# A change to a kernel

A Trainium2 kernel in raw Bass. Each change is traced through the code before it is run; then its result is given, and at the end why.

## The inputs

From the reference program:

~~~python
D_MODEL = 1024
BATCH = 1
SEQ = 512
DEPTH = 1
GRID_W = 64
CTX_LEN = 256
EPS = 1e-6
NA_HEADS = 8
HEAD_DIM = 64
NA_WIDTH = NA_HEADS * HEAD_DIM
NA_ROWS = 8
NA_COLS = 16
ROPE_THETA = 10000.0
SSD_HEADS = 8
SSD_HEAD_DIM = 64
SSD_WIDTH = SSD_HEADS * SSD_HEAD_DIM
SSD_GROUPS = 2
SSD_STATE = 128
SSD_CONV = 3
SSD_CHUNK = 128
GN = SSD_GROUPS * SSD_STATE
XBC_WIDTH = SSD_WIDTH + 2 * GN
MIX_WIDTH = NA_WIDTH + SSD_WIDTH
IN_WIDTH = 3 * NA_WIDTH + SSD_WIDTH + XBC_WIDTH + 2 * SSD_HEADS
D_FF = 2816
FFN_CONV = 3
N_MIXERS = 2
ATT_Q_HEADS = 16
ATT_KV_HEADS = 4
ATT_GROUP = ATT_Q_HEADS // ATT_KV_HEADS
ATT_HEAD_DIM = 64
WINDOW = 128
ATT_BLOCK = 128
REL_BUCKETS = 32
REL_MAX_DIST = 128
RET_HEADS = 4
RET_QK_DIM = D_MODEL // RET_HEADS
RET_V_DIM = 2 * RET_QK_DIM
RET_CHUNK = 128
ROPE_BASE = 10000.0
FFN_HIDDEN = -(-8 * D_MODEL // (3 * 256)) * 256
_drawn_inputs = setup_inputs
def setup_inputs(seed=0):
    out = dict(first_inputs(seed))
    for name, value in second_inputs(seed + 1).items():
        if name != "x":
            out[name + "_2"] = value
    return out
def setup_inputs(seed=0):
    import zlib
    import numpy as np
    out = dict(_drawn_inputs(seed))
    spreads = {}
    factors = {'ctx': 17.372,
     'rpb': 7.085,
     'ssd_conv_b': 8.0,
     'ssd_d': 8.0,
     'ffn_conv_b': 8.0,
     'att_sink_2': 8.0,
     'mix_norm_pre_2': 4.493,
     'mix_norm_post_2': 3.291,
     'ffn_norm_pre_2': 3.019,
     'ffn_norm_post_2': 4.415,
     'c_ctx': 5.075}
    for name, (base, spread) in spreads.items():
        noise = np.random.default_rng([zlib.crc32(name.encode()), seed]).standard_normal(out[name].shape)
        drawn = base * np.exp(spread * noise) if base else spread * noise
        out[name] = __import__('jax').numpy.asarray(drawn.astype(out[name].dtype))
    for name, factor in factors.items():
        out[name] = (out[name] * factor).astype(out[name].dtype)
    return out
~~~

## The kernel

This version passes the check below. Parts that the changes do not touch are left out, as marked.

~~~python
from contextlib import ExitStack
import concourse.bass as bass
import numpy as np
from concourse import mybir
ALU = mybir.AluOpType
ACT = mybir.ActivationFunctionType
F32 = mybir.dt.float32
F32R = mybir.dt.float32r
AX_X = mybir.AxisListType.X
P = 128
D = 1024
DC = D // P
S = 512
CTX = 256
ROWS = 8
# ... lines 16 to 18 left out
HEADS = 8
# ... lines 20 to 24 left out
BLK = 2048
# ... lines 26 to 37 left out
for _n, _w in [("norm1", 8), ("norm2", 8), ("final", 8), ("mixpre", 8), ("mixpost", 8), ("ffnpre", 8),
               ("ffnpost", 8), ("ssdnorm", 4), ("conv", 32), ("d", 4), ("fconv", 4 * FC), ("adab", 48),
               ("adab2", 48), ("cvec", 16), ("c2", 8), ("sink", 16), ("dtb", 16), ("alog", 16), ("relb", 16)]:
    PCOL[_n] = (_at, _w)
# ... lines 42 to 48 stand in the diff
ARENA = 28672
A_HCTX, A_ACC1, A_VT, A_VCT, A_XSCT, A_BCT = 0, 2048, 6144, 8192, 9216, 10240
A_KT, A_KCT, A_X, A_XST, A_BT, A_CT, A_COS, A_SIN, A_TMP = 10752, 12800, 13824, 17920, 19968, 20992, 22016, 22528, 23040
# ... lines 52 to 58 stand in the diff
A_OVER = 8192
A_ASIDE = {57: 0, 58: 4096, 90: 8192, 91: 12288}
class Chain:
# ... lines 62 to 67 left out
    def loop(self, i, per):
        self.turn, self.per, self.at = i * per, per, self.n
# ... lines 70 to 72 left out
def build(nc, T):
    es = ExitStack()
    with es:
# ... lines 76 to 79 left out
        ps = [es.enter_context(nc.psum_tensor(f"bank{i}", [P, 512], F32)) for i in range(8)]
# ... lines 81 to 91 left out
        ysq_buf = sb("y_squares", [P, S])
        wdt_hl = sb("w_dt_parts", [P, DC * 32], F32R)
        with nc.sbuf_tensor("arena", [P, ARENA], F32) as arena:
            pass
        sb("arena_start", [P, A_OVER])
        over = sb("arena_rounded", [P, 16384], F32R)
        sb("arena_end", [P, ARENA - A_OVER - 16384])
        def view(tensor, at, *dims):
            v = tensor[:, at:at + int(np.prod(dims))]
            if len(dims) == 2:
                return v.rearrange("p (a b) -> p a b", b=dims[1])
            if len(dims) == 3:
                return v.rearrange("p (a b c) -> p a b c", b=dims[1], c=dims[2])
            return v
        def view4(tensor, at, a, b, c):
            return tensor[:, at:at + a * b * c].rearrange("p (a b c) -> p a b c", b=b, c=c)
        def A(at, *dims):
            return view(arena, at, *dims)
        def par_(name, rows=P):
            return par[0:rows, PCOL[name][0]:PCOL[name][0] + PCOL[name][1]]
        def con_(name):
            return con[:, CCOL[name][0]:CCOL[name][0] + CCOL[name][1]]
        ident, trif, trib, ones = con_("ident"), con_("trif"), con_("trib"), con_("ones")
# ... lines 115 to 124 left out
        neg_a = small[:, 368:384]
        neg_sink, sink_in, ctx_top = view(small, 256, 16), view(small, 272, 16), view(small, 288, 16)
        dtok = view(small, 520, 6, 32)
        cscol = view(small, 712, 2, 48)
        tmp48 = view(small, 808, 2, 48)
        wend = view(small, 904, 2, 48)
# ... lines 131 to 159 left out
        add_left, add_right, x_left, x_right, x_bias, x_root, x_inv, xn_left, xn_right = map(sem, (
            "add_left", "add_right", "x_left", "x_right", "x_bias", "x_root", "x_inv", "xn_left", "xn_right"))
        at1 = {n: sem(f"att1_{n}") for n in ("scores", "top", "nmax", "probs", "rinv", "norm", "ptr", "pt", "pv", "ohi", "olo")}
# ... lines 163 to 169 stand in the diff
        row_slot = [ada[:, 0:BLK], ada[:, BLK:], A(A_ACC1, BLK), A(A_ACC1 + BLK, BLK)]
        X, XR, HC = A(A_X, DC, S), A(A_XR, DC, S), A(A_HCTX, DC, CTX)
        row1, row2 = A(A_ROW1, 1024), A(A_ROW2, 1024)
        HID = A(A_HID, FC, S)
        q1, kT, kcT, vcT = A(A_QT, 4, S), A(A_KT, 4, S), A(A_KCT, 4, CTX), A(A_VCT, 4, CTX)
        xsT, xscT, bT, bcT, cT, zT = (A(A_XST, 4, S), A(A_XSCT, 4, CTX), A(A_BT, 2, S), A(A_BCT, 2, CTX),
                                      A(A_CT, 2, S), A(A_ZT, 4, S))
        vkey, vctx, xtok, btok = A(A_VKEY, 8, 512), A(A_VCTX, 2, 512), A(A_XTOK, 6, 512), A(A_BTOK, 6, 256)
        cosT, sinT, tmp = A(A_COS, S), A(A_SIN, S), A(A_TMP, 4, 512)
        bias_tab = [ada[:, 0:BLK], ada[:, BLK:], A(A_BIAS2, BLK)]
        bias_w = [v.rearrange("p (r h c) -> p r h c", h=NA_HEADS, r=8) for v in bias_tab]
        dtraw, dt_col = arena[0:32, A_DTRAW:A_DTRAW + S + CTX], [view(ysq_buf, 96 * k, 6, 16) for k in range(4)]
# ... lines 182 to 185 left out
        def high_aside(act, b):
            act.wait_ge(raw_in[b % 2], 16 * (b // 2 + 1))
            nc.scalar.activation(aside[b][0], w_raw[b % 2][:], ACT.Copy).then_inc(hi_done, 1)
        def low_aside(pool, b):
            pool.wait_ge(hi_done, b + 1)
            for q in range(4):
                part = slice(q * 512, q * 512 + 512)
# ... lines 193 to 203 left out
        def high(act, b, off=0, used=None):
# ... lines 205 to 207 left out
            nc.scalar.activation(w_hi[b % 2][:], w_raw[b % 2][:], ACT.Copy).then_inc(hi_done, 1)
        def low(pool, b, off=0, used=None):
# ... lines 210 to 212 left out
            for q in range(4):
                part = slice(q * 512, q * 512 + 512)
                last = nc.gpsimd.tensor_tensor(w_lo[b % 2][:, part], w_raw[b % 2][:, part], w_hi[b % 2][:, part], ALU.subtract)
            last.then_inc(lo_done, 1)
        def chunk_products(b, ft, bank, k, first=0, final=DC - 1):
            hi, lo = (w[b % 2][:, :].rearrange("p (f k n) -> p f k n", f=2, k=DC) for w in (w_hi, w_lo))
# ... lines 219 to 242 left out
        def down_products(pe, b, off, gslot, bank_free=None):
            pe.wait_ge(lo_done, b + 1 + off)
            hi, lo = (w[b % 2][:, :].rearrange("p (k f n) -> p k f n", k=2, f=DC) for w in (w_hi, w_lo))
# ... lines 246 to 264 left out
        def row_product(w, slot, k, t, h, start, stop):
            part, cols = slice(t * P, t * P + P), slice(512 * h, 512 * h + 512)
# ... lines 267 to 304 left out
        def mean(pe, r, buf, bank, n=S):
# ... lines 306 to 308 left out
                last = nc.tensor.matmul(ps[bank][:, t:t + 1], s[:, t * P:(t + 1) * P], con_("mean")[:, 0:1], start=True, stop=True)
# ... lines 310 to 313 left out
                nc.tensor.matmul(ps[bank][:, t:t + 1], buf[:, 2, t * P:(t + 1) * P], con_("mean")[:, 0:1], start=t == 0, stop=False)
# ... lines 315 to 317 left out
                last = nc.tensor.matmul(ps[bank][:, t:t + 1], buf[:, 1, t * P:(t + 1) * P], con_("mean")[:, 0:1], start=False, stop=t == 3)
# ... lines 319 to 323 left out
        def root(act, r, bank, n=S, eps="eps"):
# ... lines 325 to 351 left out
        def normalise(dve, link, m, src, xn, hb, bank, gain, shift, aside=None):
# ... lines 353 to 398 left out
        NG = 16
        SCORE1, TURN1, WEIGH1 = (4, 5, 6, 0), (1, 2), (7, 3)
        prob1, pt1 = [A(at, 512) for at in A_PROB], [A(at, 4, 256) for at in A_PT]
        def attention1_pe(pe, turns):
# ... lines 403 to 417 left out
            def turn(G, odd):
# ... lines 419 to 424 left out
                for kb in range(4):
                    part = slice(kb * 128, (kb + 1) * 128)
                    last = nc.tensor.transpose(ps[TURN1[u % 2]][:, part], prob1[u % 4][:, part], ident)
                last.then_inc(s["ptr"], 1)
            def weigh(G):
# ... lines 430 to 435 left out
                for kb in range(4):
                    for odd in range(2):
                        head, half = slice(128 * j + 64 * odd, 128 * j + 64 * odd + 64), slice(128 * odd, 128 * odd + 128)
# ... lines 439 to 450 left out
        def out1(G):
            j, t = G // 4, G % 4
            hi, lo = (h[:, j:j + 1, :].rearrange("p a (r t c) -> p (a t) r c", r=ROWS, t=4)[:, t] for h in (h_hi, h_lo))
            return hi, lo, ps[WEIGH1[G % 2]][:, 0:128].rearrange("p (r c) -> p r c", r=ROWS)
        def attention1_act(act, turns):
# ... lines 456 to 463 left out
            def copy(G, odd):
# ... lines 465 to 470 left out
                nc.scalar.activation(pt1[G % 2][:, :, 128 * odd:128 * odd + 128],
                                     ps[TURN1[u % 2]][:, :].rearrange("p (k q) -> p k q", k=4), ACT.Copy).then_inc(s["pt"], 1)
            def out_high(G):
                act.wait_ge(s["pv"], G + 1)
                hi, lo, src = out1(G)
                nc.scalar.activation(hi, src, ACT.Copy).then_inc(s["ohi"], 1)
# ... lines 477 to 488 left out
        def attention1_dve(dve, turns):
            s = at1
            def top(G, odd):
                j, t, u = G // 4, G % 4, 2 * G + odd
                local = ps[SCORE1[u % 4]][:, 0:256].rearrange("p (r c) -> p r c", r=ROWS)
                col = slice(u % 16, u % 16 + 1)
                dve.wait_ge(s["scores"], u + 1)
                nc.vector.tensor_reduce(ctx_top[:, col], ps[SCORE1[u % 4]][:, 256:512], AX_X, ALU.min).then_inc(s["top"], 1)
                dve.wait_ge(s["top"], u + 1)
                nc.vector.tensor_tensor_reduce(out=local, in0=local, in1=bias_w[VARIANT[t]][:, :, 2 * j + odd, :], scale=-1.0,
                                               scalar=ctx_top[:, col], op0=ALU.add, op1=ALU.min,
                                               accum_out=neg_max[:, col]).then_inc(s["nmax"], 1)
# ... lines 501 to 504 left out
            def out_low(G):
                dve.wait_ge(s["ohi"], G + 1)
                hi, lo, src = out1(G)
                nc.vector.tensor_tensor(lo, src, hi, ALU.subtract).then_inc(s["olo"], 1)
            for G in turns:
# ... lines 510 to 517 left out
                if G in (7, 9, 11, 13):
# ... lines 519 to 522 left out
                        dve.wait_ge(lo_done, B_OUT + 1)
                    part = slice(q * 512, q * 512 + 512)
                    last = nc.vector.tensor_tensor(w_lo[1][:, part], w_raw[1][:, part], w_hi[1][:, part], ALU.subtract)
                    if q == 3:
# ... lines 527 to 532 stand in the diff
                pool.wait_ge(s["rinv"], u // 2 + 1)
                nc.gpsimd.tensor_scalar(prob1[u % 4], prob1[u % 4], row_inv[:, u % 16:u % 16 + 1], 1.0,
                                        ALU.mult, ALU.mult).then_inc(s["norm"], 1)
                if u in (9, 13, 17, 21):
# ... lines 537 to 540 left out
                    part = slice(q * 512, q * 512 + 512)
                    last = nc.gpsimd.tensor_tensor(w_lo[0][:, part], w_raw[0][:, part], w_hi[0][:, part], ALU.subtract)
                    if q == 3:
                        last.then_inc(lo_done, 1)
        NG = 16
# ... lines 546 to 550 left out
        def span2(G):
            g, t = G // 4, G % 4
            lo, hi = max(t - 1, 0), min(t + 1, 3) + 1
# ... lines 554 to 559 left out
        def attention2_pe(pe, ahead):
            s = at2
            def scores(G, hq):
                g, t, lo, hi = span2(G)
# ... lines 564 to 570 left out
            def turn(G, hq):
                g, t, lo, hi = span2(G)
# ... lines 573 to 577 left out
                for kb in range(hi - lo):
                    part = slice(kb * 128, (kb + 1) * 128)
                    last = nc.tensor.transpose(ps[hq][:, part], prob2[:, (4 * G + hq) % 8, part], ident)
                last.then_inc(s["ptr"], 1)
            def weigh(G):
                g, t, lo, hi = span2(G)
# ... lines 584 to 621 left out
        def pair_of(G, pair):
            at = 4 * (G % 4) + 2 * pair
            return slice(at, at + 2)
        def attention2_act(act, ahead):
            s = at2
            def exp(G, hq):
                g, t, lo, hi = span2(G)
# ... lines 629 to 635 left out
            def copy(G, hq):
                g, t, lo, hi = span2(G)
# ... lines 638 to 682 left out
        def attention2_dve(dve, link, ahead):
# ... lines 684 to 686 left out
            def top(G, hq):
                g, t, lo, hi = span2(G)
# ... lines 689 to 709 left out
            def copy(G):
                g, t, lo, hi = span2(G)
# ... lines 712 to 751 left out
        def attention2_pool(pool):
            s = at2
            for G in range(NG):
                g, t, lo, hi = span2(G)
                for hq in range(4):
                    if hq % 2 == 0:
                        pool.wait_ge(s["rinv"], 2 * G + hq // 2 + 1)
                    u, w = 4 * G + hq, 128 * (hi - lo)
                    nc.gpsimd.tensor_scalar(prob2[:, u % 8, 0:w], prob2[:, u % 8, 0:w], row_inv[:, u % 16:u % 16 + 1], 1.0,
                                            ALU.mult, ALU.mult).then_inc(s["norm"], 1)
                if G in (8, 9, 10, 11):
                    if G == 8:
                        pool.wait_ge(hi_done, B_O + 2)
                    part = slice((G - 8) * 512, (G - 8) * 512 + 512)
                    last = nc.gpsimd.tensor_tensor(w_lo[0][:, part], w_raw[0][:, part], w_hi[0][:, part], ALU.subtract)
                    if G == 11:
                        last.then_inc(lo_done, 1)
        hin = A(A_HIN, 8, 512)
# ... lines 770 to 778 stand in the diff
        AFTER = [[None, 0, 1, 2, 3], [None, 3, 2, 1, 0]]
        tri = [trif, trib]
        def heads(v):
            return v.rearrange("p (h q) -> p h q", h=8)
        def groups(v):
            return v.rearrange("p (g e) i -> p g e i", g=2)
        def chunk_of(v, c):
            return v[:, :, c * 128:(c + 1) * 128]
        def ssd_pool():
            pool = nc.gpsimd
            pool.wait_ge(sd["wend"], 3)
            for n in range(10):
                d, c = n % 2, ORDER[n % 2][n // 2]
                if n >= 2:
                    pool.wait_ge(sd["st"], n - 1)
                w = wend[:, d, c * 8:(c + 1) * 8].unsqueeze(2).to_broadcast([P, 8, 64])
# ... lines 795 to 807 stand in the diff
                    y_gate(pool, c - 1)
            y_gate(pool, 3)
        def y_gate(pool, c):
            pool.wait_ge(sd["yf"], c + 1)
            nc.gpsimd.tensor_tensor(chunk_of(xsT, c), chunk_of(xsT, c), chunk_of(zT, c), ALU.mult).then_inc(sd["yz"], 1)
        def ssd_pe(pe):
# ... lines 814 to 822 left out
            def sums(c):
                if c:
                    pe.wait_ge(sd["cb"], 2 * c)
                for g in range(2):
                    last = nc.tensor.matmul(ps[0][:, g * 128:(g + 1) * 128], chunk_of(bT, c)[:, g], chunk_of(cT, c)[:, g],
# ... lines 828 to 852 stand in the diff
                    pe.wait_ge(sd["cbf"], 2 * c + d + 1)
                    for h in range(HEADS):
                        out, cols = head_out(h)
                        last = nc.tensor.matmul(out, x_dt[u][:, cols], decay[u][:, h, :], start=False, stop=d == 1 and h >= 6)
                last.then_inc(sd["y"], 1)
            def y_mean(c):
                pe.wait_ge(sd["sq"], c + 1)
                for f in range(4):
# ... lines 861 to 879 stand in the diff
            outputs(3)
            y_mean(2)
            lead_half(2)
            y_mean(3)
            lead_half(3)
        def y_spread(pe):
            pe.wait_ge(sd["root"], 2)
            for t in range(4):
# ... lines 888 to 908 stand in the diff
            y_squares(act, 2)
            y_squares(act, 3)
            act.wait_ge(sd["mean"], 4)
            nc.scalar.activation(y_root, ps[7][:, 0:4], ACT.Sqrt, bias=con_("eps")).then_inc(sd["root"], 1)
            for hp in range(4):
                act.wait_ge(sd["yn"], hp + 1)
                nc.scalar.activation(h_hi[:, 4 + hp, :], xsT[:, hp, :], ACT.Copy).then_inc(sd["hi"], 1)
        def y_squares(act, c):
            act.wait_ge(sd["yz"], c + 1)
            if c:
                act.wait_ge(sd["mean"], c)
            nc.scalar.activation(y_sq, chunk_of(xsT, c), ACT.Square).then_inc(sd["sq"], 1)
        def ssd_dve(dve, link):
            for n in range(10):
                d, k, c = n % 2, n // 2, ORDER[n % 2][n // 2]
                new = state0[:, d, :] if k == 0 else hin[:, 4 * d + AFTER[d][k], :]
                if k:
                    old = state0[:, d, :] if k == 1 else hin[:, 4 * d + AFTER[d][k - 1], :]
                    dec = cdec[:, c * 16 + 8 * d:c * 16 + 8 * d + 8].unsqueeze(2).to_broadcast([P, 8, 64])
                    dve.wait_ge(sd["stf"], n - 1)
                    link(nc.vector.tensor_tensor(heads(new), heads(old), dec, ALU.mult))
                dve.wait_ge(sd["st"], n + 1)
                if k:
                    nc.vector.tensor_tensor(new, new, ps[5 + d][:, :], ALU.add).then_inc(sd["stf"], 1)
# ... lines 933 to 957 stand in the diff
                cb = cbm[c % 2][:, 2 * d:2 * d + 2, :].unsqueeze(2).to_broadcast([P, 2, 4, 128])
                nc.vector.tensor_tensor(groups(decay[n % 4]), groups(decay[n % 4]), cb, ALU.mult).then_inc(sd["cbf"], 1)
            def y_out(c):
                dve.wait_ge(sd["y"], c + 1)
                for f in range(4):
                    dst = xsT[:, f, c * 128:(c + 1) * 128]
# ... lines 964 to 980 stand in the diff
            dve.wait_ge(sd["root"], 3)
            for hp in range(5):
                if hp < 4:
                    nc.vector.scalar_tensor_tensor(out=xsT[:, hp, :], in0=xsT[:, hp, :], scalar=par_("ssdnorm")[:, hp:hp + 1],
                                                   in1=ps[7][:, :], op0=ALU.mult, op1=ALU.mult).then_inc(sd["yn"], 1)
                if hp:
                    dve.wait_ge(sd["hi"], hp)
                    nc.vector.tensor_tensor(h_lo[:, 3 + hp, :], xsT[:, hp - 1, :], h_hi[:, 3 + hp, :], ALU.subtract)\
                        .then_inc(sd["lo"], 1)
        @block.sync
        def _(sp):
# ... lines 992 to 1007 left out
            sp.dma_start(arena[:, A_COS:A_COS + 1024], T["cs"]).then_inc(cs_in, 16)
# ... lines 1009 to 1123 left out
        def _(pe):
# ... lines 1125 to 1146 left out
            def ctx_product(n, off=0):
                hi, lo = (w[(n // 2) % 2][:, :].rearrange("p (f k n) -> p f k n", f=2, k=DC) for w in (w_hi, w_lo))
# ... lines 1149 to 1209 left out
            def turn_dt():
                pe.wait_ge(dt_act, 1)
                pe.wait_ge(ctx_free, N_CTX)
                for c in range(6):
                    last = nc.tensor.matmul(ps[4][:, 16 * c:16 * c + 16], dtraw[:, c * 128:(c + 1) * 128], con_("sumtwo")[0:32, :], start=True, stop=True)
                last.then_inc(sd["tr"], 1)
            def dt_sums():
                pe.wait_ge(sd["tok"], 1)
# ... lines 1218 to 1223 stand in the diff
                    turn_group(k)
                if n == 15:
                    dt_products()
# ... lines 1227 to 1232 left out
            pe.wait_ge(sd["wend"], 2)
# ... lines 1234 to 1315 left out
                last = nc.tensor.matmul(ps[4][:, 4 + t:5 + t], SQF[:, 2, t * P:(t + 1) * P], con_("mean")[:, 0:1], start=True, stop=True)
# ... lines 1317 to 1339 left out
            for j in range(4):
                pe.wait_ge(xrt_out, (5, 6, 8, 8)[j])
                for f in range(4):
                    at = 4 * (j % 2) + f
# ... lines 1344 to 1445 left out
        def _(act):
# ... lines 1447 to 1472 left out
            for c in range(DC):
                nc.scalar.activation(hc_hi[:, c, :], HC[:, c, :], ACT.Identity, bias=mod1[:, c, 1:2], scale=gain1[:, c, 1:2]).then_inc(hctx_high, 1)
                act.wait_ge(hctx_high, 2 * c + 1)
                nc.scalar.activation(HC[:, c, :], HC[:, c, :], ACT.Identity, bias=mod1[:, c, 1:2],
                                     scale=gain1[:, c, 1:2]).then_inc(hctx_high, 1)
            taps = 0
            for n, (kind, j) in enumerate(KINDS):
# ... lines 1480 to 1486 left out
                if kind in ("xs", "b", "c"):
# ... lines 1488 to 1491 left out
                    for dst, src, buf, made, summed in todo:
# ... lines 1493 to 1496 left out
                        nc.scalar.activation(buf, src, ACT.Identity, bias=conv[:, 3, m:m + 1],
                                             scale=conv[:, 1, m:m + 1]).then_inc(tap_done, 1)
# ... lines 1499 to 1507 left out
                if kind == "z" and j == 0:
                    act.wait_ge(dt_done, 1)
                    nc.scalar.activation(dtraw[:, 0:S], ps[6][0:32, :], ACT.Copy)
                    nc.scalar.activation(dtraw[:, S:], ps[7][0:32, 0:CTX], ACT.Copy).then_inc(dt_act, 1)
                if kind == "z" and j == 1:
                    nc.scalar.activation(neg_a, par_("alog"), ACT.Exp).then_inc(dt_act, 1)
                    act.wait_ge(dt_dve, 1)
                    nc.scalar.activation(dt_col[1], dt_col[1], ACT.Exp).then_inc(dt_act, 1)
# ... lines 1516 to 1523 left out
                if kind == "q":
# ... lines 1525 to 1527 left out
                    for q in range(4):
                        to, of = slice(32 * q, 32 * q + 32), slice(32 * (q ^ 1), 32 * (q ^ 1) + 32)
                        last = nc.scalar.activation(tmp[to, 2 + j % 2, :], ps[n % 4][of, :], ACT.Copy)
                    last.then_inc(rot_done, 1)
                for k in TR_AFTER.get(n, ()):
# ... lines 1533 to 1535 left out
                    nc.scalar.activation(TR[k][1], ps[6 + k % 2][:, :], ACT.Copy).then_inc(tr_out, 1)
                if n % 2 and n < 23:
                    high(act, n // 2 + 2)
                if 5 <= n < 8:
                    load_ada(act, T["ada1"][2 * n + 2], 2 * n + 2)
# ... lines 1541 to 1546 stand in the diff
            attention1_act(act, range(2, 4))
            high(act, B_OUT + 1)
            attention1_act(act, range(4, NG + 2))
            ssd_act(act)
            def gate(b0, f0, conv_taps, u, i=0):
# ... lines 1552 to 1554 left out
                if conv_taps:
                    j = 2 * i + u
                    nc.scalar.activation(buf, bank[:, :], ACT.Identity, bias=fconv[:, 3, bass.ds(j, 1)],
                                         scale=fconv[:, 1, bass.ds(j, 1)]).then_inc(tap_done, 1)
# ... lines 1559 to 1563 left out
            def glu(b0, f0, conv_taps, n):
# ... lines 1565 to 1568 left out
                for t in range(2):
                    act.wait_ge(low_chunks_read, n)
                    nc.scalar.activation(h_hi[:, 2 * t:2 * t + 2, :], HID[:, 2 * t:2 * t + 2, :], ACT.Copy).then_inc(g_hi, 1)
                gate(b0, f0, conv_taps, 21)
            def hidden_high(chunk, slot):
                nc.scalar.activation(h_hi[:, slot:slot + 2, :], HID[:, chunk, :], ACT.Copy).then_inc(g_hi, 1)
# ... lines 1575 to 1680 left out
            def y_statistic(q, t):
# ... lines 1682 to 1688 left out
                nc.scalar.activation(y_inverse[:, t:t + 1], y_part[:, 2 * t + 1:2 * t + 2], ACT.Sqrt, bias=y_mean[:, t:t + 1],
                                     scale=1.0 / D).then_inc(o_root, 1)
            def x_statistic(t):
# ... lines 1692 to 1695 left out
                nc.scalar.activation(x_inverse[:, t:t + 1], x_part[:, 2 * t:2 * t + 1], ACT.Sqrt, bias=x_mean[:, t:t + 1],
                                     scale=1.0 / D).then_inc(x_root, 1)
# ... lines 1698 to 1724 left out
        def _(dve):
            link = Chain(dve, dve_ch)
            def add_ada1(c):
                s = c % 2
                dve.wait_ge(ada_in[s], 16 * (c // 2 - 3))
                for f in range(2):
                    at, src = 2 * (c - 8) + f, ada[:, s * BLK + f * D:s * BLK + (f + 1) * D]
# ... lines 1732 to 1765 left out
            for c in range(DC):
                dve.wait_ge(aff_done, c + 1)
                nc.vector.tensor_tensor(h_lo[:, c, :], HB1[:, c % 2, :], h_hi[:, c, :], ALU.subtract).then_inc(h_low, 1)
                if c == 1:
                    dve.wait_ge(scale_out, 2)
                    nc.vector.tensor_tensor(HC, HC, ps[5][:, 0:CTX].unsqueeze(1).to_broadcast([P, DC, CTX]), ALU.mult).then_inc(hctx_scaled, 1)
# ... lines 1772 to 1775 left out
            for c in range(0, DC, 2):
                dve.wait_ge(hctx_high, 2 * c + 4)
                nc.vector.tensor_tensor(hc_lo[:, c:c + 2, :], HC[:, c:c + 2, :], hc_hi[:, c:c + 2, :], ALU.subtract).then_inc(hctx_low, 1)
            dve.wait_ge(wdt_h, 1)
            nc.vector.tensor_tensor(wdt_parts[:, :, 16:32], wdt[:].rearrange("p (k n) -> p k n", k=DC), wdt_parts[:, :, 0:16], ALU.subtract).then_inc(wdt_ready, 1)
            dve.wait_ge(con2_in, 16)
            dve.wait_ge(cs_in, 16)
            def rope(src, dst, scale, turned=None):
# ... lines 1784 to 1786 left out
                if turned is None:
# ... lines 1788 to 1792 left out
                    nc.vector.tensor_tensor(dst, tmp[:, 0, :], tmp[:, 1, :], ALU.add).then_inc(tile_free, 1)
# ... lines 1794 to 1797 left out
                nc.vector.tensor_tensor(dst.rearrange("p (t r c) -> p r t c", t=4, r=ROWS), one, two, ALU.add).then_inc(tile_free, 1)
            def dt_step(j):
                r = dt_col
                if j == 0:
# ... lines 1802 to 1806 left out
                    nc.vector.tensor_scalar(r[2], r[1], 1.0, None, ALU.add).then_inc(dt_dve, 1)
                    dve.wait_ge(dt_dve, 2)
                    link(nc.vector.tensor_scalar(r[3], r[2], -1.0, None, ALU.add))
                    nc.vector.tensor_tensor(r[1], r[1], r[3], ALU.subtract).then_inc(dt_dve, 1)
                elif j == 1:
                    dve.wait_ge(dt_dve, 3)
                    dve.wait_ge(dt_act, 4)
                    link(nc.vector.tensor_scalar(neg_a, neg_a, -1.0, None, ALU.mult))
                    link(nc.vector.reciprocal(r[2], r[2]))
# ... lines 1816 to 1825 stand in the diff
                        last = nc.vector.tensor_tensor(tmp48[:, d, :].rearrange("p (c h) -> p c h", c=6), tot[:, d],
                                                       cscol[:, d, :].rearrange("p (c h) -> p c h", c=6), ALU.subtract)
                    last.then_inc(sd["col"], 1)
            taps = 0
            for n, (kind, j) in enumerate(KINDS):
# ... lines 1831 to 1859 left out
                if n == 3:
                    dve.wait_ge(brow_done, 1)
                    nc.vector.tensor_tensor(brow, ps[7][0:16, :], negrow, ALU.add).then_inc(brow_sb, 1)
# ... lines 1863 to 1871 left out
                if n == 20:
                    dve.wait_ge(sd["wend"], 2)
# ... lines 1874 to 1876 left out
                    last.then_inc(sd["wend"], 1)
# ... lines 1878 to 1880 left out
            dve.wait_ge(sd["wend"], 3)
# ... lines 1882 to 1986 left out
            def add_row(q, t, post):
# ... lines 1988 to 1995 left out
                for h in range(2):
                    half = slice(512 * h, 512 * h + 512)
# ... lines 1998 to 2000 left out
                nc.vector.tensor_tensor(XRT[:, t, 512:D], XRT[:, t, 512:D], turn_sum[:, t % 2, 512:D], ALU.add).then_inc(add_right, 1)
            def right_square(t):
                dve.wait_ge(add_right, t + 1)
                right = XRT[:, t, 512:D]
                nc.vector.tensor_tensor_reduce(out=turn_sum[:, t % 2, 512:D], in0=right, in1=right, scale=1.0, scalar=0.0, op0=ALU.mult,
                                               op1=ALU.add, accum_out=x_part[:, 2 * t + 1:2 * t + 2]).then_inc(x_right, 1)
                dve.wait_ge(x_right, t + 1)
                nc.vector.tensor_scalar(x_mean[:, t:t + 1], x_part[:, 2 * t + 1:2 * t + 2], 1.0 / D, EPS, ALU.mult, ALU.add).then_inc(x_bias, 1)
# ... lines 2009 to 2021 left out
            for c in range(DC):
                dve.wait_ge(aff_done, 24 + c + 1)
                nc.vector.tensor_tensor(h_lo[:, c, :], HB2[:, c % 2, :], h_hi[:, c, :], ALU.subtract).then_inc(h_low, 1)
# ... lines 2025 to 2044 left out
def t5_bucket(rel):
# ... lines 2046 to 2048 left out
    nf = np.maximum(n, 1).astype(np.float32)
    ratio = np.log(nf / np.float32(exact)) / np.float32(np.log(MAX_DIST / exact))
    large = np.minimum(exact + (ratio * np.float32(nb - exact)).astype(np.int32), nb - 1)
    return np.where(rel > 0, nb, 0) + np.where(n < exact, n, large)
def constants():
    i = np.arange(P)
    f32 = np.float32
    trif = (i[:, None] <= i[None, :]).astype(f32)
# ... lines 2057 to 2063 stand in the diff
        start = np.clip(qc - NA_COLS // 2, 0, 64 - NA_COLS)
        kc = KEY_COL[t] + np.arange(32)
        window[VARIANT[t]] = (kc[None] >= start[:, None]) & (kc[None] < start[:, None] + NA_COLS)
    tok = np.arange(S)
    freqs = f32(10000.0) ** (-np.arange(16, dtype=f32) / f32(16))
    ang = np.concatenate([(tok // 64).astype(f32)[:, None] * freqs, (tok % 64).astype(f32)[:, None] * freqs], axis=1)
    cos, sin = np.cos(ang).T.astype(f32), np.sin(ang).T.astype(f32)
    cs = np.concatenate([np.tile(cos, (4, 1)), np.concatenate([-sin, sin, -sin, sin])], axis=1)
    rel = np.arange(512) - 255
# ... lines 2073 to 2077 left out
def kernel(**inputs):
# ... lines 2079 to 2081 left out
    def cols(v):
# ... lines 2083 to 2122 left out
    for name, v in p.items():
        at, n = PCOL[name]
# ... lines 2125 to 2128 left out
    con, inside, cs, con2 = constants()
# ... lines 2130 to 2144 left out
~~~

## The check

Each version is built for the chip and then run in the instruction-level simulator with its race detector on. The run must end, and the outputs must be finite and agree with the reference within bounds. A version can fail by a data race, a semaphore race, a deadlock, NaN or inf, wrong values, a read of memory that it has not written, or a refusal by the build. The simulator fills memory that was never written with NaN and refuses most reads of bytes that still belong to an earlier tile.

## Change 1, to the kernel above

~~~diff
--- before.py
+++ after.py
@@ -42,7 +42,8 @@
     _at += _w
 NPAR = _at
 CCOL, _at = {}, 0
-for _n, _w in [("ident", 128), ("trif", 128), ("trib", 128), ("ones", 128), ("mean", 128), ("mean512", 128), ("eps", 1), ("epseps", 1), ("sumtwo", 16)]:
+for _n, _w in [("ident", 128), ("trif", 128), ("trib", 128), ("ones", 128), ("mean", 128), ("mean512", 128), ("eps", 1), ("epseps", 1), ("sumtwo", 16),
+               ("rowhead", 8), ("rowlow", 1), ("rowchunk", 4)]:
     CCOL[_n] = (_at, _w)
     _at += _w
 NCON = _at
@@ -52,7 +53,7 @@
 A_QT, A_BIAS2, A_ZT, A_CON2, A_HCH = 13824, 15872, 25088, 17920, 13824
 A_VCTX, A_VKEY, A_DTRAW, A_XTOK, A_BTOK, A_ROW1 = 0, 2048, 1024, 6144, 27136, 27136
 A_PROB, A_PT = [9216, 9728, 10240, 1024], [23552, 22016]
-A_HIN, A_XW, A_STATE, A_XDT, A_CS, A_CB, A_E = 2048, [23040, 24576], 1024, 0, 10240, 14336, 22016
+A_HIN, A_XW, A_STATE, A_XDT, A_CS, A_CB, A_ROWS, A_ROWSEL = 2048, [23040, 24576], 1024, 0, 10240, 14336, 15360, 17408
 A_XR, A_HID, A_ROW2, A_T, A_SQ = 0, 4096, 15360, 21504, 23552
 A2_PT, A2_BIAS, A2_Q, A2_K, A2_PROB = 2048, 5120, 8192, 16384, 20480
 A_PROW, A_TURN, A_XN, A_JUNK, A_XRT = 0, 2048, 16384, 20480, 24576
@@ -163,7 +164,7 @@
         at2 = {n: sem(f"att2_{n}") for n in ("scores", "nmax", "probs", "sinkin", "sinke", "rinv", "norm",
                                               "ptr", "pt_act", "pt_dve", "pv", "ohi", "olo")}
         sd = {n: sem(f"ssd_{n}") for n in ("tr", "tok", "cs", "col", "wend", "xw", "st", "stf", "cb", "cbf", "bc",
-                                           "diff", "dmin", "dexp", "e", "bcf", "m", "y", "yf", "yz", "sq", "mean", "root", "yn", "hi", "lo")}
+                                           "diff", "dmin", "dexp", "z", "t", "m", "y", "yf", "yz", "sq", "mean", "root", "yn", "hi", "lo")}
         brow_dram = nc.dram_tensor("bias_rows", (16, 512), F32, kind="Internal").ap()
         copies_dram = nc.dram_tensor("bias_copies", (16, P, 512), F32, kind="Internal").ap()
         block = es.enter_context(nc.Block())
@@ -527,6 +528,10 @@
                         last.then_inc(lo_done, 1)
                 if G >= 4:
                     out_low(G - 4)
+                if G in (NG + 1, NG + 2):
+                    d = G - NG - 1
+                    nc.vector.tensor_tensor(rows_of[:, d], row_parts[:, 128 * d:128 * d + 128].unsqueeze(1).to_broadcast([P, 8, 128]),
+                                            con_("rowhead").unsqueeze(2).to_broadcast([P, 8, 128]), ALU.mult).then_inc(sd["diff"], 1)
         def attention1_pool(pool):
             s = at1
             for u in range(2 * NG):
@@ -770,9 +775,11 @@
         state0, xw = A(A_STATE, 2, 512), [A(at, 512) for at in A_XW]
         decay = [view(ada, 1024 * u, 8, 128) for u in range(4)]
         x_dt = [A(A_XDT + 512 * u, 512) for u in range(4)]
-        c_exp = [A(A_CS + 1024 * u, 8, 128) for u in range(4)]
+        carry = [A(A_CS + 512 * n, 512) for n in range(8)]
+        ecum = tmp48
+        row_parts, dt_rep = ysq_buf[:, 0:256], [view(ysq_buf, 256 + 128 * d, 4, 4, 8) for d in range(2)]
+        rows_of, row_sel = view(over, A_ROWS - A_OVER, 2, 8, 128), view(over, A_ROWSEL - A_OVER, 4, 128)
         cbm = [A(A_CB + 512 * u, 4, 128) for u in range(2)]
-        ex = [A(A_E + 1024 * u, 8, 128) for u in range(2)]
         y_root = small[:, 1004:1008]
         y_sq = ysq_buf[:, :].rearrange("p (f n) -> p f n", f=4)
         ORDER = [[4, 5, 0, 1, 2], [5, 4, 3, 2, 1]]
@@ -795,13 +802,10 @@
                 nc.gpsimd.tensor_tensor(heads(xw[d]), heads(xtok[:, c, :]), w, ALU.mult).then_inc(sd["xw"], 1)
             for n in range(8):
                 c, d = n // 2, n % 2
-                pool.wait_ge(sd["e"], n + 1)
                 if n == 0:
                     pool.wait_ge(at1["pv"], NG)
                 if n >= 4:
                     pool.wait_ge(sd["y"], c - 1)
-                cfac = chunk_of(cT, c).unsqueeze(2).to_broadcast([P, 2, 4, 128])
-                nc.gpsimd.tensor_tensor(groups(c_exp[n % 4]), groups(ex[d]), cfac, ALU.mult).then_inc(sd["bcf"], 1)
                 dtc = dtok[:, c, 8 * d:8 * d + 8].unsqueeze(2).to_broadcast([P, 8, 64])
                 nc.gpsimd.tensor_tensor(heads(x_dt[n % 4]), heads(xtok[:, c, :]), dtc, ALU.mult).then_inc(sd["m"], 1)
                 if n >= 3 and d == 1:
@@ -828,25 +832,31 @@
                                             start=True, stop=True)
                 last.then_inc(sd["cb"], 1)
                 for d in range(2):
-                    n = 2 * c + d
-                    if n >= 2:
-                        pe.wait_ge(sd["diff"], n - 1)
-                    for h in range(HEADS):
-                        col = dtok[:, c, 16 + 8 * d + h:17 + 8 * d + h]
-                        last = nc.tensor.matmul(ps[1 + 2 * d + h // 4][:, (h % 4) * 128:(h % 4 + 1) * 128],
-                                                col.to_broadcast([P, P]), tri[d], start=True, stop=True)
-                    last.then_inc(sd["bc"], 1)
+                    for half in range(2):
+                        m = 4 * c + 2 * d + half
+                        if m >= 3:
+                            pe.wait_ge(sd["dmin"], m - 2)
+                        last = nc.tensor.matmul(ps[1 + m % 3][:, :], row_sel[:, c, :],
+                                                rows_of[:, d, 4 * half:4 * half + 4, :].rearrange("p h i -> p (h i)"), start=True, stop=True)
+                        last.then_inc(sd["bc"], 1)
+            def carried(c):
+                for d in range(2):
+                    if c:
+                        pe.wait_ge(sd["t"], 2 * c + d - 1)
+                    for g in range(2):
+                        last = nc.tensor.matmul(ps[4 + 3 * d][:, g * 256:(g + 1) * 256], chunk_of(cT, c)[:, g], hin[:, 4 * d + c, g * 256:(g + 1) * 256],
+                                                start=True, stop=True)
+                    last.then_inc(sd["z"], 1)
             def outputs(c):
                 if c >= 2:
                     pe.wait_ge(sd["yf"], c - 1)
                 def head_out(h):
                     return ps[5 + c % 2][64 * (h % 2):64 * (h % 2) + 64, h // 2 * 128:(h // 2 + 1) * 128], slice(h * 64, h * 64 + 64)
                 for d in range(2):
-                    u = 2 * (c % 2) + d
-                    pe.wait_ge(sd["bcf"], 2 * c + d + 1)
-                    for h in range(HEADS):
-                        out, cols = head_out(h)
-                        nc.tensor.matmul(out, hin[:, 4 * d + c, cols], c_exp[u][:, h, :], start=d == 0 and h < 2, stop=False)
+                    pe.wait_ge(sd["t"], 2 * c + d + 1)
+                    for f in range(4):
+                        part = slice(f * 128, (f + 1) * 128)
+                        nc.tensor.matmul(ps[5 + c % 2][:, part], carry[2 * c + d][:, part], ident, start=d == 0 and f == 0, stop=False)
                 for d in range(2):
                     u = 2 * (c % 2) + d
                     pe.wait_ge(sd["m"], 2 * c + d + 1)
@@ -861,19 +871,22 @@
                     last = nc.tensor.matmul(ps[7][:, c:c + 1], y_sq[:, f, :], con_("mean512")[:, 0:1], start=f == 0, stop=f == 3)
                 last.then_inc(sd["mean"], 1)
             pe.wait_ge(at1["olo"], NG)
+            pe.wait_ge(sd["diff"], 3)
             sums(0)
             pe.wait_ge(sd["stf"], 10)
+            carried(0)
             def lead_half(k):
                 for n in range(4):
                     chunk_products(B_OUT + n // 2, n % 2, ps[n], k)
             for c in range(3):
+                carried(c + 1)
                 sums(c + 1)
                 outputs(c)
+            pe.wait_ge(sd["t"], 8)
             y_mean(0)
             pe.wait_ge(lo_done, B_OUT + 2)
             pe.wait_ge(sd["cb"], 8)
-            pe.wait_ge(sd["e"], 8)
-            pe.wait_ge(sd["diff"], 8)
+            pe.wait_ge(sd["dmin"], 16)
             lead_half(0)
             y_mean(1)
             lead_half(1)
@@ -888,21 +901,21 @@
                 last = nc.tensor.matmul(ps[7][:, t * P:(t + 1) * P], y_root[:, t:t + 1].to_broadcast([P, P]), ident, start=True, stop=True)
             last.then_inc(sd["root"], 1)
         def ssd_act(act):
-            for n in range(9):
-                if n < 8:
-                    c, d = n // 2, n % 2
-                    act.wait_ge(sd["bc"], n + 1)
-                    if n >= 2:
-                        act.wait_ge(sd["bcf"], n - 1)
-                    for half in range(2):
-                        last = nc.scalar.activation(ex[d][:, 4 * half:4 * half + 4, :].rearrange("p a b -> p (a b)"),
-                                                    ps[1 + 2 * d + half][:, :], ACT.Exp)
-                    last.then_inc(sd["e"], 1)
-                if n:
-                    act.wait_ge(sd["diff"], n)
-                    nc.scalar.activation(decay[(n - 1) % 4], decay[(n - 1) % 4], ACT.Relu, scale=-1.0).then_inc(sd["dmin"], 1)
-                    act.wait_ge(sd["dmin"], n)
-                    nc.scalar.activation(decay[(n - 1) % 4], decay[(n - 1) % 4], ACT.Exp, scale=-1.0).then_inc(sd["dexp"], 1)
+            nc.scalar.activation(row_sel, con_("rowchunk").unsqueeze(2).to_broadcast([P, 4, 128]), ACT.Copy).then_inc(sd["diff"], 1)
+            for n in range(1, 9):
+                c, d = (n - 1) // 2, (n - 1) % 2
+                if n >= 5:
+                    act.wait_ge(sd["y"], c - 1)
+                for half in range(2):
+                    m = 2 * n - 2 + half
+                    act.wait_ge(sd["bc"], m + 1)
+                    for h in range(4):
+                        at = c * 8 + 4 * half + h
+                        last = nc.scalar.activation(decay[(n - 1) % 4][:, 4 * half + h, :], ps[1 + m % 3][:, h * 128:(h + 1) * 128], ACT.Relu,
+                                                    scale=-1.0, bias=cscol[:, d, at:at + 1])
+                    last.then_inc(sd["dmin"], 1)
+                act.wait_ge(sd["dmin"], 2 * n)
+                nc.scalar.activation(decay[(n - 1) % 4], decay[(n - 1) % 4], ACT.Exp, scale=-1.0).then_inc(sd["dexp"], 1)
                 if n >= 6 and n % 2 == 0:
                     y_squares(act, n // 2 - 3)
             sqrt_table()
@@ -933,25 +946,20 @@
                 else:
                     nc.vector.tensor_copy(new, ps[5 + d][:, :]).then_inc(sd["stf"], 1)
             dve.wait_ge(sd["stf"], 10)
-            def exponents(n):
+            def masked(c):
+                dve.wait_ge(sd["cb"], 2 * c + 1)
+                if c >= 2:
+                    dve.wait_ge(sd["cbf"], 2 * c - 2)
+                for e in range(2):
+                    last = nc.vector.tensor_tensor(cbm[c % 2][:, 2 * e:2 * e + 2, :],
+                                                   ps[0][:, 0:256].rearrange("p (g i) -> p g i", g=2),
+                                                   tri[e].unsqueeze(1).to_broadcast([P, 2, 128]), ALU.mult)
+                last.then_inc(sd["cb"], 1)
+            def carry_out(n):
                 c, d = n // 2, n % 2
-                if d == 0:
-                    dve.wait_ge(sd["cb"], 2 * c + 1)
-                    if c >= 2:
-                        dve.wait_ge(sd["cbf"], n - 2)
-                    for e in range(2):
-                        last = nc.vector.tensor_tensor(cbm[c % 2][:, 2 * e:2 * e + 2, :],
-                                                       ps[0][:, 0:256].rearrange("p (g i) -> p g i", g=2),
-                                                       tri[e].unsqueeze(1).to_broadcast([P, 2, 128]), ALU.mult)
-                    last.then_inc(sd["cb"], 1)
-                dve.wait_ge(sd["e"], n + 1)
-                if n >= 4:
-                    dve.wait_ge(sd["y"], c - 1)
-                for half in range(2):
-                    col = cscol[:, d, c * 8 + 4 * half:c * 8 + 4 * half + 4].unsqueeze(2).to_broadcast([P, 4, 128])
-                    last = nc.vector.tensor_tensor(decay[n % 4][:, 4 * half:4 * half + 4, :],
-                                                   ps[1 + 2 * d + half][:, :].rearrange("p (h i) -> p h i", h=4), col, ALU.subtract)
-                last.then_inc(sd["diff"], 1)
+                dve.wait_ge(sd["z"], n + 1)
+                nc.vector.tensor_tensor(heads(carry[n]), heads(ps[4 + 3 * d][:, :]),
+                                        ecum[:, d, c * 8:c * 8 + 8].unsqueeze(2).to_broadcast([P, 8, 64]), ALU.mult).then_inc(sd["t"], 1)
             def factors(n):
                 c, d = n // 2, n % 2
                 dve.wait_ge(sd["dexp"], n + 1)
@@ -964,17 +972,19 @@
                     last = nc.vector.scalar_tensor_tensor(out=dst, in0=dst, scalar=par_("d")[:, f:f + 1],
                                                           in1=ps[5 + c % 2][:, f * 128:(f + 1) * 128], op0=ALU.mult, op1=ALU.add)
                 last.then_inc(sd["yf"], 1)
-            exponents(0)
-            for n in range(8):
-                if n % 2:
-                    factors(n)
-                    if n < 7:
-                        exponents(n + 1)
-                    if n >= 3:
-                        y_out(n // 2 - 1)
-                else:
-                    exponents(n + 1)
-                    factors(n)
+            masked(0)
+            carry_out(0)
+            carry_out(1)
+            for c in range(4):
+                factors(2 * c)
+                if c < 3:
+                    carry_out(2 * c + 2)
+                factors(2 * c + 1)
+                if c < 3:
+                    masked(c + 1)
+                    carry_out(2 * c + 3)
+                if c:
+                    y_out(c - 1)
             y_out(3)
             dve.wait_ge(sd["root"], 1)
             nc.vector.reciprocal(y_root, y_root).then_inc(sd["root"], 1)
@@ -1218,6 +1228,11 @@
                 nc.tensor.matmul(ps[5][:, 0:48], trif, dtok[:, :, 16:24], start=True, stop=True)
                 nc.tensor.matmul(ps[5][:, 48:96], trib, dtok[:, :, 24:32], start=True, stop=True)
                 nc.tensor.matmul(ps[5][:, 96:192], ones, dtok[:, :, 16:32], start=True, stop=True).then_inc(sd["cs"], 1)
+                for d in range(2):
+                    for c in range(4):
+                        col = dt_rep[d][:, c].rearrange("p r h -> p (r h)")
+                        last = nc.tensor.matmul(ps[5][32 * c:32 * c + 32, 192 + 128 * d:320 + 128 * d], col, tri[d], start=True, stop=True)
+                last.then_inc(sd["cs"], 1)
             for n in range(4, 22):
                 w_in_tile(n, ctx=n < N_CTX)
                 for k in TR_AFTER.get(n, ()):
@@ -1541,6 +1556,8 @@
                 if kind == "q" and j == 0:
                     act.wait_ge(sd["col"], 1)
                     nc.scalar.activation(wend, tmp48, ACT.Exp).then_inc(sd["wend"], 1)
+                    act.wait_ge(sd["wend"], 1)
+                    nc.scalar.activation(ecum, cscol, ACT.Exp)
                     nc.scalar.activation(cdec[:, :], ps[5][:, 96:192], ACT.Exp).then_inc(sd["wend"], 1)
                 if kind == "q" and j == 2:
                     attention1_act(act, range(1))
@@ -1816,10 +1833,15 @@
                     link(nc.vector.tensor_tensor(r[1], r[1], r[2], ALU.mult))
                     link(nc.vector.tensor_tensor(r[3], r[3], r[1], ALU.add))
                     link(nc.vector.scalar_tensor_tensor(out=dtok[:, :, 0:16], in0=r[0], scalar=0.0, in1=r[3], op0=ALU.max, op1=ALU.add))
-                    nc.vector.tensor_tensor(dtok[:, :, 16:32], dtok[:, :, 0:16], neg_a.unsqueeze(1).to_broadcast([P, 6, 16]), ALU.mult)\
-                        .then_inc(sd["tok"], 1)
+                    link(nc.vector.tensor_tensor(dtok[:, :, 16:32], dtok[:, :, 0:16], neg_a.unsqueeze(1).to_broadcast([P, 6, 16]), ALU.mult))
+                    for d in range(2):
+                        last = nc.vector.tensor_copy(dt_rep[d], dtok[:, 0:4, 16 + 8 * d:24 + 8 * d].unsqueeze(2).to_broadcast([P, 4, 4, 8]))
+                    last.then_inc(sd["tok"], 1)
                 elif j == 2:
-                    dve.wait_ge(sd["cs"], 1)
+                    dve.wait_ge(sd["cs"], 2)
+                    link(nc.vector.tensor_copy(wdt_hl[:, :], ps[5][:, 192:448]))
+                    link(nc.vector.scalar_tensor_tensor(out=row_parts, in0=wdt_hl[:, :], scalar=con_("rowlow"), in1=ps[5][:, 192:448],
+                                                        op0=ALU.mult, op1=ALU.add))
                     link(nc.vector.tensor_copy(cscol, ps[5][:, 0:96].rearrange("p (d m) -> p d m", d=2)))
                     tot = ps[5][:, 96:192].rearrange("p (c d h) -> p d c h", c=6, d=2)
                     for d in range(2):
@@ -2057,7 +2079,9 @@
     con = np.concatenate([np.eye(P, dtype=f32), trif, np.ascontiguousarray(trif.T), np.ones((P, P), f32),
                           np.full((P, P), 1.0 / D, f32), np.full((P, P), 1.0 / 512, f32),
                           np.full((P, 1), EPS, f32), np.full((P, 1), EPS * EPS, f32),
-                          (i[:, None] % 16 == np.arange(16)[None, :]).astype(f32)], axis=1)
+                          (i[:, None] % 16 == np.arange(16)[None, :]).astype(f32),
+                          (i[:, None] % 8 == np.arange(8)[None, :]).astype(f32), -(i[:, None] % 16 >= 8).astype(f32),
+                          ((i[:, None] // 32 == np.arange(4)[None, :]) & (i[:, None] % 32 < 16)).astype(f32)], axis=1)
     window = np.zeros((3, 16, 32), bool)
     for t in range(4):
         qc = 16 * t + np.arange(16)
~~~

### Trace

1. Hunks in order.
 - `CCOL` gains rowhead (8), rowlow (1), rowchunk (4).
 - `A_E` goes; `A_ROWS` 15360 and `A_ROWSEL` 17408 come.
 - Semaphores `e`, `bcf` go; `z`, `t` come.
 - attention1 DVE writes `rows_of` at G = 17, 18 (`diff`).
 - `c_exp`, `ex` go; `carry` (10240..14336), `ecum = tmp48`, `row_parts`, `dt_rep` (in `ysq_buf`), `row_sel` come.
 - Pool loses the `e` wait and the `c_exp` product.
 - PE: broadcasts become F32R products in banks 1..3; `carried` uses banks 4 and 7; the carried part of y enters through `ident`.
 - ACT: Relu straight from PSUM. DVE: `masked`, `carry_out`.
 - `dt_sums`: eight matmuls into bank 5, columns 192..448. ACT: `ecum`. DVE: `dt_rep`, `row_parts`. Host constants.

2. Constants. The host appends 8 + 1 + 4 columns in the order of the `CCOL` list. SBUF growth is 52 bytes per partition if `con` follows `NCON`; its allocation is left out.

3. `dt_rep`. `ysq_buf` 256..512 overlaps `dt_col[2]` (192..288) and `dt_col[3]` (288..384). Could a copy destroy a value still needed? The dtok operation that reads r[0] and r[3] is under `link`, so it has finished. The two copies end in `tok`, which PE awaits. `view(…, 4, 4, 8)` spans 128 columns, so the two do not overlap each other.

4. Bank 5. For c = 3, d = 1, the output is partitions 96..128, columns 320..448; the stationary operand is [128, 32], moving 128 columns. By the Trainium skill's tensor-engine page, start partition 96 is a legal column tile. `start=True` clears bits and not data, so the sums in 0..192 survive. All four quadrants receive both d blocks, so DVE's read of `ps[5][:, 192:448]` on 128 partitions finds written data. DVE waits `cs` 2, the last increment. ACT reads bank 5 only after `col`, which DVE posts after its PSUM reads.

5. Row arithmetic. `wdt_hl` has DC*32 = 256 columns: width matches. Rows with p%16 >= 8 become raw minus rounded; the others stay raw and are rounded on the write into `rows_of`. rowhead keeps p%8 == h; rowchunk keeps 16 partitions of chunk c. For head h the sum is one high plus one low row: the cumulative sum. Is `wdt_hl` still wanted by `dt_products`? dt values pass through `dt_done`, `dt_act`, `tok`, `cs` before the overwrite, so that read is past.

6. `ecum` over `tmp48`. ACT exponentiates `tmp48` into `wend`, waits `wend` 1, then writes `ecum` from `cscol`. The increment sits on the next ACT instruction (`cdec`), and the skill calls that queue strict FIFO. DVE waits `wend` 2 at n = 20, well before `carry_out`. Index c*8+h agrees with `cscol`.

7. `rows_of` placement. 15360..17408 covers the end of q1 (13824..15872) and most of `bias_tab[2]` (15872..17920). At G = 17 DVE's own bias reads precede in its queue and are covered by the `probs` 32 that `inverse(15)` awaits first, since ACT awaited `nmax` 32 before it; and top for G = 15 awaited `scores` 32, so PE has read q1. `out_low(G - 4)` must reach G = 19 to cover all sixteen, so 17 and 18 occur. `row_sel` ends at 17920; ACT writes it after attention1_act, whose probabilities depend on all DVE tops. `cbm` ends at 15360 exactly. `A_ROW2` is also 15360; whoever fills `row2`, and when, is left out. Nothing printed puts that write inside the scan.

8. `diff` mixes increments from ACT (1) and DVE (2). Can the wait be met early? PE waits 3, the total, so no subset suffices.

9. Pool without `e`. `x_dt[2]` and `x_dt[3]` lie at 1024..2048, exactly `state0`. Formerly `e` 3 implied `stf` 10. Now the pool has only `pv` NG and, from its n = 9 state trip, `st` 8. DVE reads `state0` at n = 2, 3 under `link`. PE's eighth state product reuses bank 5 or 6 and must follow the evacuation of the sixth, which DVE does after those reads. The PE state loop's wait is left out; reuse of that bank demands it. `prob1[3]` at 1024 is finished by `pv` NG.

10. Broadcast banks. m = 3 reuses bank 1 and waits `dmin` 1, posted after ACT's four Relus of m = 0. m = 9 waits 7, m = 15 waits 13; each half posts one, so half m−3 is m−2. ACT's Exp waits `dmin` 2n, its own two halves. Relu(−row + cscol) equals the old negated difference. ACT overwrites `decay` slots at n = 5 after `y` 1, n = 7 after `y` 2: outputs(0), outputs(1).

11. `carried`. Banks 4 and 7 follow `olo` NG, so attention reads are over. c = 1 waits `t` 1 and 2; c = 3 waits 5 and 6: the previous read of the same bank each time. The two g halves use disjoint columns with start; neither accumulates. `carry[n]` has eight separate slots; slot 0 overlays prob1[2], already read by PE before `z`. y_mean enters bank 7 after `t` 8.

12. Accumulation in `outputs`. Only d = 0, f = 0 has start, writing 128 partitions: bits of the whole bank clear, so f = 1..3 overwrite, then d = 1 and the 64-partition heads add. Carry columns f hold heads 2f, 2f+1, matching `head_out`. Bank reuse waits `yf`.

13. Deadlock walk. PE: sums(0), carried(0), carried(1), sums(1), outputs(0). DVE: masked(0), carry 0, 1, factors 0, carry 2 (`z` 3 from carried(1)), factors 1, masked(1), carry 3. outputs(0) gets `cbf` 2 and `t` 2. Middle: carried(2) needs `t` 4, given; sums(2) m = 11 needs ACT n = 5, which needs `y` 1, given; masked(2), carry 5, y_out(0) follow. Pool posts `m` 4 before its gate on `yf` 1. End: ACT's y_squares(0) gets `yz` 1; sums(3) m = 15 needs n = 7 and `y` 2, given; `t` 8, `cb` 8, `dmin` 16 arrive before y_squares(1) waits on `mean` 1, which y_mean(0) supplies. No cycle appears.

14. Operands. The broadcast operands lie in `over`, F32R, and are written there as F32R by DVE and ACT. Each output is 512 fp32 columns, one bank. Relu takes a [P, 1] bias. GpSimd touches no PSUM.

15. Weighing. No printed line gives a fault. The riskiest access is the `rows_of` write over q1 and the bias table, closed for q1 by `dve.wait_ge(s["scores"], u + 1)` in top and for the bias table by the wait for `probs` 32 in `inverse(15)`. The residual risk is the unprinted fill of `row2` over 15360, which would be a race. The forecast is a pass.

Verdict before the run: it passes the check (chance of passing: 70 in 100).

### Result

The version failed with a data race.

~~~text
RaceCondition: Single-core race (core 0)
READ(arena) without proper synchronization with prior op WRITE(arena) which is DVE instruction #355, but this READ is only synchronized with DVE instructions through #354.
Prior Instruction I-8053 : DVE TensorTensor wait:S[ssd_cb]>=1 out=[dt.float32@arena_set+14336:[[28672, 128], [1, 256]]] in=[dt.float32@bank0_set:[[512, 128], [1, 256]], dt.float32@constants_set+128:[[799, 128], [0, 2], [1, 128]]] op=AluOpType.mult 
Current Instruction I-8060 : DVE TensorTensor wait:S[ssd_dexp]>=1 out=[dt.float32@ada_ring_set:[[4096, 128], [1, 1024]]] in=[dt.float32@ada_ring_set:[[4096, 128], [1, 1024]], dt.float32@arena_set+14336:[[28672, 128], [128, 2], [0, 4], [1, 128]]] op=AluOpType.mult  update:S[ssd_cbf]++1
~~~

## Trying a fix

The READ is I-8060, factors(0): it waits `ssd_dexp` 1 and reads cbm at 14336. The unsynchronised WRITE is I-8053, DVE #355, the first of the two products in `masked(0)`; the READ is ordered after DVE only through #354. Before the change, `exponents` wrote cbm and then posted `diff`; ACT awaited `diff` before posting `dexp`, so `dexp` also covered the mask. The new ACT takes its input from `bc` and posts `dexp` with no DVE increment after the mask. The `z` waits in `carry_out` do not help: carried(0) and carried(1) come without awaiting the mask. A repair must await `masked(c)`: PE posts `cb` 2c+1 and the second mask product 2c+2. Waiting 2c+2 inside `factors` serves all eight calls, chunks 1 to 3 included.

~~~diff
--- before.py
+++ after.py
@@ -963,4 +963,5 @@
             def factors(n):
                 c, d = n // 2, n % 2
+                dve.wait_ge(sd["cb"], 2 * c + 2)
                 dve.wait_ge(sd["dexp"], n + 1)
                 cb = cbm[c % 2][:, 2 * d:2 * d + 2, :].unsqueeze(2).to_broadcast([P, 2, 4, 128])
~~~

The wait counts the increment on the second mask product, which stands after the first in the DVE queue, so both writes are covered. DVE always issues `masked(c)` before `factors(2 * c)`, so no deadlock arises. PE posts 2c+3 only after awaiting 2c+2, so that extra increment is ordered. The reuse wait on `cbf` stays right. The remaining risk is a later fault that this one hid, chiefly the unprinted fill of `row2` over `rows_of` at 15360. Chance of passing: 77 in 100.

The patched version passed the check.

The pass confirms the missing wait. It does not test a chip, where the patched version was not run. The wait on `cb` 2c+2 cures the fault in the checker's order and gives up nothing of the change; the printed code shows no second place to mend. One clause of the try is false: carried(1) does run `pe.wait_ge(sd["t"], 2 * c + d - 1)`, so its first wait is for `carry_out(0)`, queued after the mask, but `factors(0)` awaits no `z` from it.

## Why change 1 failed

Rule, from the result and the Trainium skill's VectorE page: order on the DVE queue alone does not make a same-engine read after write safe. Before the change, the mask's completion came back to DVE with `diff`, through ACT's `act.wait_ge(sd["diff"], n)`.

On a chip: the page measured stale reads between consecutive ops and found one intervening DVE op enough. Here `carry_out(0)` and `carry_out(1)` stand between, so likely only the checker objects (not run).

The trace in hindsight. Step 13 ran the deciding order, "masked(0), carry 0, 1, factors 0", but only as a deadlock walk. No step asked what orders the `cbm` read in `factors` after the write in `masked`. Step 10 saw Relu move to PSUM and found the value equal to "the old negated difference", but did not note what else the removed `act.wait_ge(sd["diff"], n)` carried.

The printed code showed it: `dexp` traces back through `dmin` and `bc` to `sums(c)`, which waits `cb` 2c (for c = 0 it has no `cb` wait), two short of `masked(c)`'s mark 2c+2. So step 15's "No printed line gives a fault" was false.

Step 7's "precede in its queue" concerned a DVE write after DVE's own reads; what orders that pair in this kernel is not the queue but the `probs` wait in `inverse`, since ACT awaits `nmax` before it posts `probs`. Step 15 chose `rows_of` as the riskiest access and kept a `row2` suspicion; the patched version passed with those lines unchanged.

To carry over. When a change removes an op or a wait through which an engine's increment went to another engine and back, list every earlier write of the first engine which that round trip also ordered, and find what orders each later read of it after the write's completion.
